# A change to a kernel

A Trainium2 kernel in Tile. Each change is traced through the code before it is run; then its result is given, and at the end why.

## The inputs

From the reference program:

~~~python
D_MODEL = 1024
BATCH = 1
SEQ = 512
DEPTH = 1
HG_HEADS = 4
HG_DK = 128
HG_DV = 128
HG_WIDTH = HG_HEADS * HG_DK
HG_CHUNK = 64
DA_HEADS = 4
DA_HEAD = 64
DA_VDIM = 2 * DA_HEAD
DA_QK_WIDTH = DA_HEADS * 2 * DA_HEAD
DA_WIDTH = DA_HEADS * DA_VDIM
Q_BLOCK = 128
ROPE_THETA = 10000.0
N_GROUPS = 4
EXPERTS_PER_GROUP = 8
N_EXPERTS = N_GROUPS * EXPERTS_PER_GROUP
TOP_K = 2
D_FF_EXPERT = 512
MOE_BLOCK = 128
EPS = 1e-6
IN_COLS = 4 * HG_WIDTH + 2 * DA_QK_WIDTH + DA_WIDTH + 2 * D_MODEL
N_MEM = 256
RMS_EPS = 1e-6
RW_HEADS = 8
RW_HEAD_DIM = 64
RW_WIDTH = RW_HEADS * RW_HEAD_DIM
RW_DECAY_LORA = 64
RW_AAA_LORA = 64
RW_GATE_LORA = 128
RW_GN_EPS = 64e-5
DSA_HEADS = 8
DSA_HEAD_DIM = 64
DSA_WIDTH = DSA_HEADS * DSA_HEAD_DIM
DSA_KV_RANK = 128
IDX_HEADS = 4
IDX_DIM = 64
IDX_TOPK_MAX = 256
X_HEADS = 4
X_HEAD_DIM = 256
X_WIDTH = X_HEADS * X_HEAD_DIM
N_EXPERTS_2 = N_GROUPS * EXPERTS_PER_GROUP
TOP_K_INNER = 2
D_EXPERT = 512
MOE_BLOCK_2 = 256
RW_COLS = sum(RW_SIZES)
def setup_inputs(seed=0):
    out = dict(first_inputs(seed))
    for name, value in second_inputs(seed + 1).items():
        if name != "x":
            out[name + "_2"] = value
    return out
def setup_inputs(seed=0):
    import zlib
    import numpy as np
    out = dict(_drawn_inputs(seed))
    spreads = {}
    factors = {'rw_w2_2': 5.525,
     'rw_a0_2': 3.102,
     'rw_k_k_2': 4.039,
     'rw_k_a_2': 3.235,
     'rw_ln_w_2': 3.67,
     'rw_ln_b_2': 5.35,
     'kv_norm_2': 5.374,
     'b_gate_2': 8.0,
     'norm_cross_2': 6.153,
     'norm_mem_2': 7.185,
     'b_router_g_2': 50.6,
     'b_router_e_2': 31.152,
     'norm_final_2': 7.755,
     'norm_ffn_2': 8.0}
    for name, (base, spread) in spreads.items():
        noise = np.random.default_rng([zlib.crc32(name.encode()), seed]).standard_normal(out[name].shape)
        drawn = base * np.exp(spread * noise) if base else spread * noise
        out[name] = jnp.asarray(drawn.astype(out[name].dtype))
    for name, factor in factors.items():
        out[name] = (out[name] * factor).astype(out[name].dtype)
    return out
~~~

## The kernel

This version passes the check below. Parts that the changes do not touch are left out, as marked.

~~~python
from contextlib import ExitStack
import math
import numpy as np
import concourse.bass as bass
import concourse.tile as tile
from concourse import mybir
import concourse._compat as _compat
def _quiet(msg, *args, **kwargs):
    pass
_compat.warn_once_per_call_stack = _quiet
_compat.log.warn_once_per_call_stack = _quiet
try:
# ... lines 13 to 17 left out
BF = mybir.dt.bfloat16
# ... lines 19 to 22 left out
AX = mybir.AxisListType
PSUM = bass.MemoryType.PSUM
T = 512
D = 1024
# ... lines 27 to 31 left out
def _blocks(w, n_list):
    return [_slots(w, k, n) for n in n_list for k in range(0, w.shape[0] // 128, 4)]
# ... lines 34 to 47 left out
class Pack:
    def __init__(self):
        self.parts, self.at, self.n = [], {}, 0
    def add(self, name, a):
        self.at[name] = (self.n, a.shape[1])
        self.n += a.shape[1]
        self.parts.append(a)
    def array(self):
        return np.ascontiguousarray(np.concatenate(self.parts, axis=1), dtype=np.float32)
def prep(inp):
    g = {k: np.asarray(v) for k, v in inp.items()}
    A = {}
# ... lines 60 to 62 left out
    s = _blocks(w, order)
    s += _blocks(g["w_branch_da"][0], [0, 512])
    s += _blocks(g["w_branch_hg"][0], [0, 512])
    s += _blocks(g["w_out"][0], [0, 512])
# ... lines 67 to 77 left out
    qn, kn = g["da_q_norm"][0], g["da_k_norm"][0]
    sw = lambda v: np.concatenate([v[32:], v[:32]])
    A["rows1"] = np.concatenate([qn, kn, sw(qn), sw(kn), g["da_lambda"][0].reshape(-1)]).reshape(1, -1)
    w = g["w_in_2"][0]
    misc = np.concatenate([w[:, 1536:1792], w[:, 2432:2688]], axis=1)
    s = _blocks(misc, [0])
# ... lines 84 to 94 stand in the diff
    s += _blocks(g["w_co_2"][0], [0, 512])
    A["wd2"] = np.stack(s)
    A["wr2"], A["br2"] = _router(g, "w_router_g_2", "w_router_e_2", "b_router_g_2", "b_router_e_2")
    if "w_e_gate_2" in g:
        A["wm2"] = _experts(g["w_e_gate_2"][0], g["w_e_up_2"][0], g["w_e_down_2"][0])
    p2 = Pack()
    for nm in ("norm_mix_2", "shift_mu_2", "rw_w0_2", "rw_a0_2", "rw_k_k_2", "rw_k_a_2", "rw_ln_w_2", "rw_ln_b_2",
               "b_gate_2", "norm_cross_2", "norm_mem_2", "norm_ffn_2"):
        p2.add(nm, _cols(g[nm][0]))
    p2.add("rw_r_k_2", _cols(g["rw_r_k_2"][0].reshape(-1)))
# ... lines 105 to 107 left out
    A["lora"] = np.concatenate([g["rw_w2_2"][0], g["rw_a2_2"][0]], axis=0)
    A["g2"] = np.ascontiguousarray(g["rw_g2_2"][0])
    wuk = g["w_uk_2"][0].transpose(1, 2, 0).reshape(4, 128, 128).transpose(1, 0, 2).reshape(128, 512)
    A["wukv"] = np.ascontiguousarray(np.concatenate([wuk, g["w_uv_2"][0].reshape(128, 512)], axis=1))
    pos = np.arange(T, dtype=np.float32)
# ... lines 113 to 116 left out
    rope = np.concatenate([cs, cs, -sn, sn], axis=1)
    A["rope"] = np.ascontiguousarray(rope.reshape(4, 128, 128).transpose(1, 0, 2).reshape(128, 512))
    c = Pack()
    c.add("ident", np.eye(128, dtype=np.float32))
# ... lines 121 to 133 left out
    c2.add("bd64", np.kron(np.eye(2, dtype=np.float32), np.ones((64, 64), np.float32)))
    m = np.concatenate([i64[None, :] > i64[:, None], i64[None, :] >= i64[:, None]], axis=1).astype(np.float32)
    c2.add("mgram", np.tile(m, (2, 1)))
# ... lines 137 to 139 left out
class Net:
    def __init__(self, tc, ins, out, at, dump=None):
        self.tc, self.nc, self.I, self.out, self.at = tc, tc.nc, ins, out, at
# ... lines 143 to 149 left out
    def split(self, hi, lo, src, scale=None, lo_eng=None):
# ... lines 151 to 157 left out
    def persistent(self):
# ... lines 159 to 165 left out
        self.dram = es.enter_context(tc.tile_pool(name="dram", bufs=1, space=bass.MemoryType.DRAM))
# ... lines 167 to 171 left out
    def col(self, t, table, name):
        o, n = self.at[table][name]
        return t[:, o:o + n]
    def bank(self, tag, shape=(128, 512), bufs=1, dt=F32):
        if tag == "a":
            self.nbank = (self.nbank + 1) % len(self.bset)
            tag, bufs = self.bset[self.nbank], 1
        return self.ps.tile(list(shape), dt, name="ps_" + tag, tag=tag, bufs=bufs)
    def banks(self, *tags):
        self.bset, self.nbank = tags, -1
    def _norm_tile(self, x, out, wk, junk=None):
        nc = self.nc
        ss = wk.tile([128, 2], F32, name="nrm_s", bufs=4)
        nc.scalar.activation(out if junk is None else junk, x, AF.Square, accum_out=ss[:, 0:1])
# ... lines 186 to 209 left out
    def _norm_tp(self, xs, gain, hi, lo):
        nc = self.nc
        w = len(xs) * 128
        for k0 in (0, 4):
            banks = [self.bank("a") for _ in range(4)]
            for t, x in enumerate(xs):
                for k, b in enumerate(banks, k0):
                    nc.tensor.transpose(b[:, t * 128:(t + 1) * 128], x[:, k * 128:(k + 1) * 128], self.c("ident"))
# ... lines 218 to 221 left out
    def tok_sums(self, b, sq, c, ind):
        g = ind.shape[1]
        for t in range(4):
            self.nc.tensor.matmul(b[:, t, c:c + g], sq[:, t * 128:(t + 1) * 128], ind, start=True, stop=True)
    def tok_spread(self, r, c, g):
        b = self.bank("a")
        for t in range(4):
            for i in range(g):
                w = 128 // g
                o = b[i * w:(i + 1) * w, t * 128:(t + 1) * 128]
                x = r[:, t, c + i:c + i + 1].to_broadcast([128, w])
                if i == 0:
                    self.nc.tensor.transpose(o, x, self.c("ident"))
                else:
                    self.nc.tensor.matmul(o, x, self.c("ident"), start=True, stop=True)
        return b
    def wslot(self, src, pool, tag="wslot"):
        n = src.shape[1] // 512
# ... lines 240 to 245 left out
    def ahead(self, n):
        while self.todo and len(self.ready) < n:
# ... lines 248 to 253 left out
            self.ready.append(self.wslot(self.todo.pop(0), *p))
    def next(self):
        self.ahead(1)
        return self.ready.pop(0)
    def row(self):
        if not self.cur:
# ... lines 260 to 268 stand in the diff
            wl = wk.tile([128, 512], F32R, name="wl", bufs=split_bufs)
            with self.tc.high_priority():
                self.split(wh, wl, raw)
            st, sp = k == 0, k == nk - 1
            ah, al = [a[k] if isinstance(a, list) else a[:, k, :] for a in act]
            for j, b in enumerate(banks):
                c = slice(j * 128, (j + 1) * 128)
                if mode == "T":
                    self.mm3(b[:, :ah.shape[1]], (wh[:, c], wl[:, c]), (ah, al), st, sp)
                else:
                    self.mm3(b, (ah[:, c], al[:, c]), (wh, wl), st, sp)
        for j, b in enumerate(banks):
            evac(j, b)
    def dense1(self, rings, late):
        tc, nc, I = self.tc, self.nc, self.I
        es = ExitStack()
        A = es.enter_context(tc.tile_pool(name="d1a", bufs=1))
        ex = ExitStack()
        B = ex.enter_context(tc.tile_pool(name="d1b", bufs=1, side="right"))
        wk = es.enter_context(tc.tile_pool(name="d1w", bufs=1))
        self.plan(halves(I["wd1"], 0, 27), [es.enter_context(tc.tile_pool(name="ring1", bufs=2))])
        k4 = lambda shape: B.tile(shape, F32, name="k4", bufs=2)
        k2 = lambda shape: wk.tile(shape, F32, name="k2", bufs=3)
        k3 = lambda shape: B.tile(shape, F32, name="k3", bufs=4)
        big = lambda tag, shape=(128, 4, 512), dt=F32: B.tile(list(shape), dt, name=tag, tag=tag)
        dense = lambda nk, act, mode, evac: self.dense(nk, act, mode, evac, wk, split_bufs=3)
        xin = big("C", (128, 4, D))
        for t in range(4):
            nc.sync.dma_start(xin[:, t, :], I["x"][t])
        nc.scalar.dma_start(self.c("ident"), I["consts"][:, 0:128])
# ... lines 299 to 304 left out
        col = lambda nm: self.col(cols, "cols1", nm)
        ident = self.c("ident")
        hT = [A.tile([128, 8, 512], F32R, name="hT%d" % i) for i in range(2)]
# ... lines 308 to 319 left out
        tmp = big("gt3", (128, 2048))
# ... lines 321 to 338 left out
        cc = tmp[:, 1024:1536].rearrange("p (t i d) -> p t i d", t=4, i=2)
# ... lines 340 to 367 left out
        dgn = A.tile([128, 128], BF, name="dgn")
        nc.vector.tensor_copy(dgn, self.c("negdiag"))
        idb = A.tile([128, 128], BF, name="idb")
# ... lines 371 to 377 left out
        nc.scalar.activation(ss, ss, AF.Sqrt, scale=1.0 / 64, bias=self.eps)
        rr = A.tile([128, 4, 2, 8], F32, name="da_rr")
# ... lines 380 to 399 left out
        for h in range(4):
            vh = dv[:, :, h * 128:(h + 1) * 128]
            aT = B.tile([128, 4, 512], F32, name="aT", bufs=2)
            for i in range(4):
                n = (i + 1) * 128
                qs = slice(i * 128, n)
                st = wk.tile([128, 8], F32, name="da_st", bufs=4)
                ps = []
                for m in range(2):
# ... lines 409 to 415 left out
                    nc.scalar.activation(pe[:, :n], b[:, :n], AF.Exp, scale=0.125, bias=st[:, 2 + m:3 + m],
                                         accum_out=st[:, 4 + m:5 + m])
# ... lines 418 to 439 left out
        nc.scalar.activation(r, b, AF.Sqrt, scale=1.0 / 128, bias=self.eps)
# ... lines 441 to 447 left out
        th = big("D")
# ... lines 449 to 469 left out
        for h in range(4):
            v4 = lambda t: t.rearrange("p (c t) -> p c t", t=64)
# ... lines 472 to 488 left out
        S = B.tile([128, 4, 128], F32, name="hgS", bufs=2)
        nc.vector.memset(S, 0.0)
        for m in range(4):
# ... lines 492 to 497 left out
            sc = k2([128, 4, 64])
# ... lines 499 to 504 left out
            for p in range(2):
                r = slice(p * 64, (p + 1) * 64)
                c = slice(m * 128 + p * 64, m * 128 + p * 64 + 64)
                So = S
                if 2 * m + p < 7:
# ... lines 510 to 512 left out
                    S = B.tile([128, 4, 128], F32, name="hgS", bufs=2)
# ... lines 514 to 536 left out
        gt = {}
# ... lines 538 to 550 left out
        mx = [A.tile([128, 8, 512], F32R, name="hT%d" % i, tag="hT%d" % i) for i in range(2)]
# ... lines 552 to 601 left out
                nc.tensor.transpose(b[:, t * 128:(t + 1) * 128], self.acc[:, t, k * 128:(k + 1) * 128], self.c("ident"))
# ... lines 603 to 620 left out
    def moe(self, W, ring, memory=False):
        tc, nc = self.tc, self.nc
        es = ExitStack()
        L = es.enter_context(tc.tile_pool(name="moe", bufs=1))
        acc, cm, br, rs, lps, gain = self.acc, self.cm, self.br, self.rs, self.lps, self.gain
        cget = lambda nm: self.col(cm, "constsm", nm)
        ident, iota, pidx = self.c("ident"), cget("iota"), cget("pidx")
# ... lines 628 to 633 left out
        xgs = lambda: self.late.tile([128, 8, 256], F32, name="xg", tag="xg")
# ... lines 635 to 678 left out
        rk = L.tile([128, 3, 4, 2], F32, name="rk")
# ... lines 680 to 721 left out
        def scat(sid):
            S = L.tile([128, 512], F32R, name="S", bufs=2)
# ... lines 724 to 726 left out
        def ffn(xg, c0, halves, gr, S):
# ... lines 728 to 744 left out
            hT = L.tile([128, 4, 128], F32, name="hidT", bufs=2)
# ... lines 746 to 765 left out
        def extra():
# ... lines 767 to 771 left out
            with tc.For_i(0, n):
# ... lines 773 to 792 left out
                xg = xgs()
# ... lines 794 to 805 left out
        def keys_values():
# ... lines 807 to 815 left out
            for v in range(2):
                for i in range(2):
                    banks = [self.bank("a") for _ in range(2)]
                    for k in range(8):
                        raw = self.row()
                        wh = L.tile([128, 512], F32R, name="S", bufs=2)
# ... lines 822 to 839 left out
        xg = None
        for p in range(16):
# ... lines 842 to 868 left out
            if p % 2 == 0:
# ... lines 870 to 876 left out
                xg = xgs()
                gather(oh, 256, xg)
            if p == 0:
                krow = L.tile([128, 2, 512], F32, name="krow")
                for j in range(2):
                    b = self.bank("a", bufs=4)
                    for t in range(4):
                        nc.tensor.transpose(b[:, t * 128:(t + 1) * 128], key[:, t, j:j + 1].to_broadcast([128, 128]), ident)
                    nc.scalar.activation(krow[:, j, :], b, AF.Copy)
            c0 = (p % 2) * 128
            if p % 2 == 0:
                gcs = []
                for q in range(2):
                    b = self.bank("d3", (128, 4))
# ... lines 891 to 898 left out
                    gcs.append(gc)
# ... lines 900 to 902 left out
            S = scat(sid)
# ... lines 904 to 911 left out
            ffn(xg, c0, [half(0), half(1)], gc, S)
# ... lines 913 to 915 left out
        return [W[2 * p + e, i] for p in range(16) for i in range(6) for e in range(2)]
    def dense2(self):
        tc, nc, I = self.tc, self.nc, self.I
        es = ExitStack()
# ... lines 920 to 929 stand in the diff
        nc.scalar.dma_start(cols, I["cols2"])
        col = lambda nm: self.col(cols, "cols2", nm)
        cst2 = A.tile([128, 256], F32, name="cst2")
        nc.scalar.dma_start(cst2, I["consts2"])
        bd64 = self.col(cst2, "consts2", "bd64")
        mgram = self.col(cst2, "consts2", "mgram")
        hT = [big("hT%d" % i, (128, 8, 512), F32R) for i in range(2)]
        xn = big("X2", (128, 4, D))
        self._norm4([self.acc[:, t, :] for t in range(4)], [xn[:, t, :] for t in range(4)], wk)
        self._norm_tp([xn[:, t, :] for t in range(4)], col("norm_mix_2"), hT[0], hT[1])
        xd = self.dram.tile([128, 4, D], F32, name="xd")
        nc.scalar.dma_start(xd, self.acc)
        lora = big("lora", (128, 512))
        nc.scalar.dma_start(lora, I["lora"])
        X4 = big("X4", (128, 2048))
        kvn = X4[:, 1600:1728]
        r2 = I["rows2"]
        nc.gpsimd.dma_start(kvn, bass.AP(tensor=r2.tensor, offset=r2.offset, ap=[[0, 128], [1, 128]]))
# ... lines 948 to 959 stand in the diff
            nc.scalar.activation(dst, b, AF.Copy, scale=omu[:, j:j + 1])
            nc.vector.scalar_tensor_tensor(dst[:, 1:512], b[:, 0:511], mu[:, j:j + 1], dst[:, 1:512],
                                           op0=ALU.mult, op1=ALU.add)
        D1 = big("pT", (128, 2048))
# ... lines 964 to 966 left out
        xw = big("xw", (128, 512))
        xg = A.tile([128, 512], F32, name="xg")
        def ev_misc(j, b):
            if j < 2:
                shifted((xw, xg)[j], b, 12 + j)
# ... lines 972 to 981 stand in the diff
        hs = A.tile([128, 4, 8], F32, name="hs")
        pair = bd64[:, 0:128:64]
        bn = self.bank("a", (128, 4, 8))
        for p in range(4):
            sq = k2([128, 512])
# ... lines 987 to 1040 stand in the diff
                sp = k2([128, 512])
                nc.vector.tensor_tensor(v4(sp), BK[:, p, :, s, :], Pc[:, p, :, None].broadcast_to([128, 8, 64]), op=ALU.mult)
                b = self.bank("a", (128, 4, 128))
# ... lines 1044 to 1088 stand in the diff
        for u in range(2):
            for e in range(2):
                p0 = u * 64 + e * 32
                s0 = (u * 2 + e) * 32
                for m in range(4):
                    for x, Zx in ((0, Zt), (1, Z)):
                        if x == 0 and e == 1:
                            continue
                        nc.sync.dma_start(Zx[p0:p0 + 32, m, :, e * 32:e * 32 + 32],
                                          xsd[s0 + m * 8:s0 + m * 8 + 8, x].rearrange("y s t -> s y t"))
        for m in range(4):
            for u in range(2):
                lo, up = slice(u * 64, u * 64 + 32), slice(u * 64 + 32, u * 64 + 64)
                b = self.bank("a", (128, 8, 32))
                for h in range(8):
                    nc.tensor.matmul(b[up, h, :], GB[lo, m, h, 32:64], Zt[lo, m, h, 0:32], start=True, stop=True,
                                     tile_position=(u * 64, u * 64 + 32))
                vt = k2([128, 8, 32])
                nc.vector.tensor_copy(vt[up], b[up])
                b = self.bank("a", (128, 8, 32))
                for h in range(8):
# ... lines 1110 to 1122 stand in the diff
                                 skip_group_check=True)
            if c:
                for q in range(4):
                    nc.tensor.matmul(b[r, 2 * q:2 * q + 2, :].rearrange("p h n -> p (h n)"), AR[:, q, c, 0, :], So[:, q, :],
                                     start=False, stop=False, skip_group_check=True)
            R = k2([128, 8, 64])
# ... lines 1129 to 1133 left out
            U = k2([128, 8, 64])
            nc.vector.tensor_copy(U[r, 0:4], b[r, 0:4])
            nc.scalar.activation(U[r, 4:8], b[r, 4:8], AF.Copy)
            bs = self.bank("a", (128, 4, 64))
            if c < 7:
                if c:
                    for e in range(2):
                        x = slice(e * 64, e * 64 + 64)
                        nc.gpsimd.tensor_tensor(Sn[x, :, x], So[x, :, x], Pc[x, :, c:c + 1].broadcast_to([64, 4, 64]),
                                                op=ALU.mult)
                for h in range(8):
                    o = bs[(h % 2) * 64:(h % 2) * 64 + 64, h // 2, :]
                    nc.tensor.matmul(o, BKt[1][r, m, h * 64:(h + 1) * 64], Vt[r, m, h * 64:(h + 1) * 64],
                                     start=(h < 2), stop=False, skip_group_check=True)
                for h in range(8):
                    o = bs[(h % 2) * 64:(h % 2) * 64 + 64, h // 2, :]
                    nc.tensor.matmul(o, BKt[0][r, m, h * 64:(h + 1) * 64], U[r, h, :], start=False, stop=False,
                                     skip_group_check=True)
                for e in range(2):
                    x = slice(e * 64, e * 64 + 64)
                    if c:
                        nc.vector.tensor_add(Sn[x, :, x], Sn[x, :, x], bs[x])
                    else:
                        nc.vector.tensor_copy(Sn[x, :, x], bs[x])
            yp = self.bank("a", (128, 4, 64))
            for h in range(8):
                o = yp[(h % 2) * 64:(h % 2) * 64 + 64, h // 2, :]
                nc.tensor.matmul(o, Vt[r, m, h * 64:(h + 1) * 64], GK[r, m, h, 64:128], start=(h < 2), stop=False,
# ... lines 1162 to 1170 left out
        ya = big("X2", (128, 2, 4, 512), F32R)
# ... lines 1172 to 1183 left out
        nc.scalar.activation(gs, bn, AF.Sqrt, scale=1.0 / 64, bias=e64)
        nc.vector.reciprocal(gs, gs)
        for p in range(4):
# ... lines 1187 to 1195 left out
            self.split(ya[:, 0, p, :], ya[:, 1, p, :], rn)
# ... lines 1197 to 1199 left out
        for k in range(8):
            raw = self.row()
            wh = wk.tile([128, 512], F32R, name="wh", bufs=3)
            wl = wk.tile([128, 512], F32R, name="wl", bufs=3)
            self.split(wh[:, 0:260], wl[:, 0:260], raw[:, 0:260])
            st, sp = k == 0, k == 7
            self.mm3(bk, (wh[:, 0:128], wl[:, 0:128]), (hT[0][:, k, :], hT[1][:, k, :]), st, sp)
            for t in range(4):
                c = slice(t * 128, (t + 1) * 128)
                o, l, r = bc[t // 2][:, t % 2, :], (hT[0][:, k, c], hT[1][:, k, c]), (wh[:, 128:260], wl[:, 128:260])
                nc.tensor.matmul(o, l[0], r[0], start=(st and t % 2 == 0), stop=False, skip_group_check=True)
# ... lines 1211 to 1213 left out
        for t in range(4):
            nc.scalar.activation(ckw[:, t, :], bc[t // 2][:, t % 2, 0:128], AF.Copy)
            nc.scalar.activation(wix[:, t, :], bc[t // 2][:, t % 2, 128:132], AF.Copy, scale=1.0 / 16)
        dgn = X4[:, 1728:1792].bitcast(BF)
        nc.vector.tensor_copy(dgn, self.c("negdiag"))
        idb = X4[:, 1792:1856].bitcast(BF)
        nc.vector.tensor_copy(idb, ident)
        cN = X4[:, 0:512].rearrange("p (t n) -> p t n", t=4)
        cT = X4[:, 512:1024]
        bias = X4[:, 1024:1600].bitcast(BF)
        cs = A.tile([128, 2, 4], F32, name="cs")
        sq = k3([128, 512])
        for t in range(4):
            nc.scalar.activation(sq[:, 0:128], ckw[:, t, :], AF.Square, accum_out=cs[:, 0, t:t + 1])
        nc.scalar.activation(cs[:, 0, :], cs[:, 0, :], AF.Sqrt, scale=1.0 / 128, bias=self.eps)
        nc.vector.reciprocal(cs[:, 1, :], cs[:, 0, :])
        for t in range(4):
            nc.vector.scalar_tensor_tensor(cN[:, t, :], ckw[:, t, :], cs[:, 1, t:t + 1], kvn, op0=ALU.mult, op1=ALU.mult)
        b = self.bank("d0")
        for t in range(4):
# ... lines 1234 to 1243 stand in the diff
                nc.tensor.matmul(b[:, :n], qix[r, h // 2, i * 128:n], kix[r, :n], start=True, stop=True)
                rl = k3([128, 512])
                nc.scalar.activation(rl[:, :n], b[:, :n], AF.Relu)
                if h == 0:
                    nc.vector.tensor_scalar(sc[:, :n], rl[:, :n], wix[:, i, 0:1], 0.0, op0=ALU.mult, op1=ALU.add)
                else:
                    nc.vector.scalar_tensor_tensor(sc[:, :n], rl[:, :n], wix[:, i, h:h + 1], sc[:, :n],
# ... lines 1251 to 1257 stand in the diff
                nc.vector.max(m8, sc[:, :n])
                nc.vector.match_replace(sc[:, :n], m8, sc[:, :n], -3.0e38)
# ... lines 1260 to 1270 stand in the diff
            nc.tensor.matmul(b, wuk[r, h // 2, :], qT[r, h // 2, :], start=True, stop=True)
            ql = big("lora" if h % 2 else "xw", (128, 512))
            nc.scalar.activation(ql, b, AF.Copy, scale=0.125)
            return ql
        pT = big("pT")
        qn = latent(0)
        for h in range(8):
            ql = qn
            bo_ = self.bank("d3")
            for i in range(4):
                n = (i + 1) * 128
                qs = slice(i * 128, n)
                b = self.bank("d%d" % (i % 2))
                nc.tensor.matmul(b[:, :n], ql[:, qs], cT[:, :n], start=True, stop=False)
                nc.tensor.matmul(b[:, :n], idb, dgn if i == 0 else bias[:, bo[i]:bo[i] + n], start=False, stop=True)
                st = wk.tile([128, 4], F32, name="st", bufs=4)
                nc.vector.reduce_max(st[:, 0:1], b[:, :n], axis=AX.X)
                nc.vector.tensor_scalar(st[:, 1:2], st[:, 0:1], -1.0, None, op0=ALU.mult)
                pe = k3([128, 512])
                nc.scalar.activation(pe[:, :n], b[:, :n], AF.Exp, bias=st[:, 1:2], accum_out=st[:, 2:3])
                nc.vector.reciprocal(st[:, 3:4], st[:, 2:3])
                nc.vector.tensor_scalar(pe[:, :n], pe[:, :n], st[:, 3:4], None, op0=ALU.mult)
                b = self.bank("d2")
                for j in range(i + 1):
                    nc.tensor.transpose(b[:, j * 128:(j + 1) * 128], pe[:, j * 128:(j + 1) * 128], ident)
                nc.scalar.activation(pT[:, i, :n], b[:, :n], AF.Copy)
                for j in range(i + 1):
                    nc.tensor.matmul(bo_[:, qs], cN[:, j, :], pT[:, i, j * 128:(j + 1) * 128], start=(j == 0), stop=(j == i))
                if i == 0 and h < 7:
                    qn = latent(h + 1)
            r = slice((h % 2) * 64, (h % 2) * 64 + 64)
            ol = k3([128, 512])
            nc.scalar.activation(ol, bo_, AF.Copy)
# ... lines 1304 to 1328 stand in the diff
                a = self.acc[:, j, i * 512:(i + 1) * 512]
                nc.vector.tensor_add(a, a, b)
            dense(8, mx, "N", ev_o)
        es.close()
    def cross(self, rings, late):
        tc, nc, I = self.tc, self.nc, self.I
        es = ExitStack()
        A = es.enter_context(tc.tile_pool(name="xa", bufs=1))
        rings([I["wd2"][j] for j in range(36, 44)])
        ex = ExitStack()
        B = ex.enter_context(tc.tile_pool(name="xb", bufs=1, side="right"))
        k2 = lambda shape: A.tile(shape, F32, name="k2", bufs=4)
        ident = self.c("ident")
# ... lines 1342 to 1344 left out
        col = lambda nm: self.col(cols, "cols2", nm)
        hT = [A.tile([128, 8, 512], F32R, name="hT0"), B.tile([128, 8, 512], F32R, name="hT1")]
        qx = B.tile([128, 8, 512], F32, name="qx")
        qn = qx.rearrange("p (t u) n -> p t (u n)", t=4)
        self._norm4([self.acc[:, t, :] for t in range(4)], [qn[:, t, :] for t in range(4)], A)
        self._norm_tp([qn[:, t, :] for t in range(4)], col("norm_cross_2"), hT[0], hT[1])
# ... lines 1351 to 1359 left out
        for i in range(2):
            self.dense(8, hT, "T", lambda j, b: nc.scalar.activation(qx[:, 4 * i + j, :], b, AF.Copy), A, split_bufs=3)
            oT.append(A.tile([128, 2, 4, 512], F32R, name="oT%d" % i, tag="hT0" if i else "oT"))
            for h in range(2 * i, 2 * i + 2):
                pT = B.tile([128, 2, 512], F32, name="xpT", bufs=2)
                for g in range(2):
# ... lines 1366 to 1370 left out
                    st = A.tile([128, 4, 2], F32, name="st", bufs=4)
# ... lines 1372 to 1374 left out
                    for u in range(2):
                        nc.scalar.activation(pe[:, u, :], b[:, u, :], AF.Exp, scale=1.0 / 16, bias=st[:, 1, u:u + 1],
                                             accum_out=st[:, 2, u:u + 1])
# ... lines 1378 to 1401 left out
    def final(self):
        tc, nc, I = self.tc, self.nc, self.I
        with tc.tile_pool(name="fin", bufs=1) as A:
# ... lines 1405 to 1418 left out
def net(tc, I, out, at, dump=None):
    N = Net(tc, I, out, at, dump)
    N.persistent()
    def rings(es, n, table, name, first, mid=[]):
        pre = es.enter_context(tc.tile_pool(name="route", bufs=1, side="right"))
        o, w = at[table][name]
        N.route_load(pre, I["wr%d" % n], I["br%d" % n], I[table][:, o:o + w])
        p = [es.enter_context(tc.tile_pool(name="ringx", bufs=2, side="right")),
             es.enter_context(tc.tile_pool(name="ringy", bufs=NRING, side="right"))]
# ... lines 1428 to 1457 left out
    A = prep(inputs)
    at = A.pop("_at")
    nc = _bacc.Bacc("TRN2", target_bir_lowering=False, num_devices=1)
    I = {}
# ... lines 1462 to 1465 left out
        I[name] = nc.dram_tensor("in_%s_dram" % name, a.shape, mybir.dt.from_np(a.dtype), kind="ExternalInput").ap()
# ... lines 1467 to 1471 left out
~~~

## The check

Each version is built for the chip and then run in the instruction-level simulator with its race detector on. The run must end, and the outputs must be finite and agree with the reference within bounds. A version can fail by a data race, a semaphore race, a deadlock, NaN or inf, wrong values, a read of memory that it has not written, or a refusal by the build. The simulator fills memory that was never written with NaN and refuses most reads of bytes that still belong to an earlier tile. Tile gives a tile its slot at its first write; tiles of one tag take their slots in the order in which the code first writes them, while other ready work may be reordered; a deadlock over slots is found when the kernel is built.

## Change 1, to the kernel above

~~~diff
--- before.py
+++ after.py
@@ -84,11 +84,9 @@
     ck = np.concatenate([w[:, 2688:2752], w[:, 2688:2752], w[:, 2304:2432], w[:, 2752:2756]], axis=1)
     ck = np.concatenate([ck, np.zeros((D, 252), np.float32)], axis=1)
     s += _blocks(ck, [0])
-    s = s[:2] + _blocks(w, [0, 512, 1024]) + s[2:] + _blocks(w, [1792])
-    wpb = _blocks(g["w_proj_b_2"][0], [0, 512])
-    s += _blocks(w, [2756, 3268, 3780, 4292])
-    s += wpb
+    s = s[:2] + _blocks(w, [512, 0, 1024]) + s[2:] + _blocks(w, [1792, 2756, 3268, 3780, 4292])
     s += _blocks(g["w_proj_a_2"][0], [0, 512])
+    s += _blocks(g["w_proj_b_2"][0], [0, 512])
     s += _blocks(g["w_out_2"][0], [0, 512])
     s += _blocks(g["w_ckv_2"][0], [0, 512, 1024, 1536])
     s += _blocks(g["w_cq_2"][0], [0, 512])
@@ -260,9 +258,9 @@
             t = self.next()
             self.cur = [t[:, k, :] for k in range(t.shape[1])]
         return self.cur.pop(0)
-    def dense(self, nk, act, mode, evac, wk, split_bufs=4, nt=4):
+    def dense(self, nk, act, mode, evac, wk, split_bufs=4, nt=4, pre="d"):
         nc = self.nc
-        banks = [self.bank("d%d" % j) for j in range(4 if mode == "T" else nt)]
+        banks = [self.bank(pre + str(j)) for j in range(4 if mode == "T" else nt)]
         for k in range(nk):
             raw = self.row()
             wh = wk.tile([128, 512], F32R, name="wh", bufs=split_bufs)
@@ -920,10 +918,10 @@
         A = es.enter_context(tc.tile_pool(name="d2a", bufs=1))
         wk = es.enter_context(tc.tile_pool(name="d2w", bufs=1))
         self.plan(halves(I["wd2"], 0, 28), [es.enter_context(tc.tile_pool(name="ring2", bufs=2))])
-        k2 = lambda shape, dt=F32: wk.tile(shape, dt, name="k2", bufs=5)
+        k2 = lambda shape, dt=F32: wk.tile(shape, dt, name="k2", bufs=4)
         k3 = lambda shape, dt=F32: wk.tile(shape, dt, name="k3", bufs=3)
         big = lambda tag, shape=(128, 4, 512), dt=F32: A.tile(list(shape), dt, name=tag, tag=tag)
-        dense = lambda nk, act, mode, evac: self.dense(nk, act, mode, evac, wk, split_bufs=3)
+        dense = lambda nk, act, mode, evac, pre="d": self.dense(nk, act, mode, evac, wk, split_bufs=3, pre=pre)
         ident = self.c("ident")
         n = sum(v[1] for v in self.at["cols2"].values())
         cols = A.tile([128, n], F32, name="cols2")
@@ -948,12 +946,13 @@
         uk = A.tile([128, 2, 4, 128], F32, name="uk")
         nc.scalar.dma_start(uk, I["wukv"].rearrange("p (a h n) -> p a h n", a=2, h=4))
         wuk, wuv = uk[:, 0], uk[:, 1].rearrange("p h n -> p (h n)")
-        cc = A.tile([128, 42], F32, name="cc2")
-        omu, hw0, ha0, oka, hbg = cc[:, 0:14], cc[:, 14:18], cc[:, 18:22], cc[:, 22:26], cc[:, 26:42]
+        cc = A.tile([128, 46], F32, name="cc2")
+        omu, hw0, ha0, oka, hbg, hka = cc[:, 0:14], cc[:, 14:18], cc[:, 18:22], cc[:, 22:26], cc[:, 26:42], cc[:, 42:46]
         nc.vector.tensor_scalar(omu, col("shift_mu_2"), -1.0, 1.0, op0=ALU.mult, op1=ALU.add)
         nc.vector.tensor_scalar(hw0, col("rw_w0_2"), 0.5, None, op0=ALU.mult)
         nc.vector.tensor_scalar(ha0, col("rw_a0_2"), 0.5, None, op0=ALU.mult)
-        nc.vector.tensor_scalar(oka, col("rw_k_a_2"), -1.0, 1.0, op0=ALU.mult, op1=ALU.add)
+        nc.vector.tensor_scalar(hka, col("rw_k_a_2"), 0.5, None, op0=ALU.mult)
+        nc.vector.tensor_scalar(oka, hka, -1.0, 1.0, op0=ALU.mult, op1=ALU.add)
         nc.vector.tensor_scalar(hbg, col("b_gate_2"), 0.5, None, op0=ALU.mult)
         mu = col("shift_mu_2")
         def shifted(dst, b, j):
@@ -972,10 +971,8 @@
             else:
                 nc.scalar.activation(qix[:, j - 2, :], b, AF.Copy)
         dense(8, hT, "T", ev_misc)
-        rkv = [big("r"), big("k"), big("v")]
-        for i in range(3):
-            dense(8, hT, "T", lambda j, b, i=i: shifted(rkv[i][:, j, :], b, 4 * i + j))
-        rr, kr, vr = rkv
+        rr, kr, vr = big("r"), big("k"), big("v")
+        dense(8, hT, "T", lambda j, b: shifted(kr[:, j, :], b, 4 + j))
         AR = self.acc.rearrange("p t n -> p (t n)").rearrange("p (q c s n) -> p q c s n", q=4, c=8, s=2)
         BK = big("X2", (128, 4, 8, 2, 64))
         v4 = lambda t: t.rearrange("p (c t) -> p c t", t=64)
@@ -987,54 +984,104 @@
             nc.scalar.activation(sq, kr[:, p, :], AF.Square, scale=col("rw_k_k_2")[:, p:p + 1])
             self.tok_sums(bn, sq, 2 * p, pair)
         nc.scalar.activation(hs, bn, AF.Sqrt)
-        nc.vector.tensor_scalar(hs, hs, 1e-12, None, op0=ALU.max)
+        nc.vector.tensor_scalar(hs, hs, 1e-12, 2.0, op0=ALU.max, op1=ALU.mult)
         nc.vector.reciprocal(hs, hs)
-        for p in range(4):
-            b = self.tok_spread(hs, 2 * p, 2)
-            nc.vector.scalar_tensor_tensor(AR[:, p, :, 0, :], v4(kr[:, p, :]), col("rw_k_k_2")[:, p:p + 1], v4(b),
-                                           op0=ALU.mult, op1=ALU.mult)
         nc.scalar.activation(xw[0:64], xw[0:64], AF.Tanh)
         nc.scalar.activation(xg, xg, AF.Tanh, scale=0.5)
-        nc.vector.tensor_scalar(xg, xg, 0.5, 0.5, op0=ALU.mult, op1=ALU.add)
         hc = -0.5 * math.exp(-0.5)
         Pc = A.tile([128, 4, 8], F32, name="Pc")
-        Vt = big("Vt")
+        tmp = big("GG1", (128, 4, 2, 512))
         for p in range(4):
             pc = slice(p * 128, (p + 1) * 128)
             b = self.bank("a")
             nc.tensor.matmul(b, lora[0:64, pc], xw[0:64], start=True, stop=True)
-            ld = k2([128, 512])
+            ld = tmp[:, p, 0]
             nc.scalar.activation(ld, b, AF.Tanh, scale=0.5, bias=hw0[:, p:p + 1])
-            nc.vector.tensor_scalar(ld, ld, hc, hc, op0=ALU.mult, op1=ALU.add)
             b = self.bank("a")
             nc.tensor.matmul(b, lora[64:128, pc], xw[64:128], start=True, stop=True)
-            aa = k2([128, 512])
-            nc.scalar.activation(aa, b, AF.Tanh, scale=0.5, bias=ha0[:, p:p + 1])
-            nc.vector.tensor_scalar(aa, aa, 0.5, 0.5, op0=ALU.mult, op1=ALU.add)
+            th = tmp[:, p, 1]
+            nc.scalar.activation(th, b, AF.Tanh, scale=0.5, bias=ha0[:, p:p + 1])
+            nc.gpsimd.tensor_scalar(ld, ld, hc, hc, op0=ALU.mult, op1=ALU.add)
             cum = k2([128, 512])
             nc.vector.tensor_tensor_scan(cum, self.c("reset"), ld, 0.0, op0=ALU.mult, op1=ALU.add)
             nc.vector.tensor_sub(ld, cum, ld)
             nc.scalar.activation(ld, ld, AF.Exp)
+            nc.scalar.activation(AR[:, p, :, 1, :], v4(cum), AF.Exp)
+            nc.scalar.activation(cum, cum, AF.Exp, scale=-1.0)
+            b = self.tok_spread(hs, 2 * p, 2)
             kkn = AR[:, p, :, 0, :]
-            nc.vector.tensor_tensor(BK[:, p, :, 0, :], kkn, v4(aa), op=ALU.mult)
-            nc.vector.scalar_tensor_tensor(kkn, kkn, -1.0, v4(ld), op0=ALU.mult, op1=ALU.mult)
-            e = k2([128, 512])
-            nc.scalar.activation(e, cum, AF.Exp)
-            nc.vector.tensor_copy(Pc[:, p, :], v4(e)[:, :, 63])
-            nc.gpsimd.tensor_mul(AR[:, p, :, 1, :], v4(rr[:, p, :]), v4(e))
-            nc.scalar.activation(cum, cum, AF.Exp, scale=-1.0)
-            nc.vector.tensor_scalar(aa, aa, col("rw_k_a_2")[:, p:p + 1], oka[:, p:p + 1], op0=ALU.mult, op1=ALU.add)
-            nc.vector.tensor_mul(aa, aa, kr[:, p, :])
+            nc.vector.scalar_tensor_tensor(kkn, v4(kr[:, p, :]), col("rw_k_k_2")[:, p:p + 1], v4(b),
+                                           op0=ALU.mult, op1=ALU.mult)
+            nc.vector.scalar_tensor_tensor(BK[:, p, :, 0, :], v4(th), 1.0, kkn, op0=ALU.add, op1=ALU.mult)
+            nc.vector.scalar_tensor_tensor(kkn, kkn, -2.0, v4(ld), op0=ALU.mult, op1=ALU.mult)
             nc.gpsimd.tensor_mul(BK[:, p, :, 0, :], BK[:, p, :, 0, :], v4(cum))
-            nc.vector.tensor_mul(BK[:, p, :, 1, :], v4(aa), v4(cum))
-            nc.vector.scalar_tensor_tensor(aa, rr[:, p, :], col("rw_r_k_2")[:, p:p + 1], aa, op0=ALU.mult, op1=ALU.mult)
+            nc.vector.tensor_scalar(th, th, hka[:, p:p + 1], oka[:, p:p + 1], op0=ALU.mult, op1=ALU.add)
+            nc.vector.tensor_mul(kr[:, p, :], th, kr[:, p, :])
+            nc.vector.tensor_mul(BK[:, p, :, 1, :], v4(kr[:, p, :]), v4(cum))
+        nc.vector.tensor_copy(Pc, AR[:, :, :, 1, 63])
+        GB = big("GG0", (128, 4, 8, 128))
+        sysd = self.dram.tile([128, 32, 32], F32, name="sysd")
+        def gram(Gx, ms, s, x):
+            w = (x.stop - x.start) * 64
+            y = slice(x.start * 64, x.stop * 64)
+            n = len(ms)
+            bs = [self.bank("a", (128, n, 4, w)) for _ in range(2)]
+            for i, m in enumerate(ms):
+                for q in range(4):
+                    for hp in range(2):
+                        r = slice(hp * 64, hp * 64 + 64)
+                        for u in range(2):
+                            c = 2 * m + u
+                            nc.tensor.matmul(bs[hp][u * 64:u * 64 + 64, i, q, :], BK[r, q, c, s, :],
+                                             AR[r, q, c, x, :].rearrange("p s n -> p (s n)"), start=True, stop=True)
+            for hp in range(2):
+                gv = Gx[:, ms[0]:ms[0] + n].rearrange("p m (q e) n -> p m q e n", e=2)[:, :, :, hp, y]
+                nc.vector.tensor_tensor(gv, bs[hp], mgram[:, None, None, y].broadcast_to([128, n, 4, w]), op=ALU.mult)
+        for m in (0, 2):
+            gram(GB, (m, m + 1), 0, slice(0, 1))
+        for u in range(2):
+            for e in range(2):
+                p0 = u * 64 + e * 32
+                s0 = (u * 2 + e) * 32
+                for m in range(4):
+                    nc.sync.dma_start(sysd[s0 + m * 8:s0 + m * 8 + 8].rearrange("y s t -> s y t"),
+                                      GB[p0:p0 + 32, m, :, e * 32:e * 32 + 32])
+        Lsy, Xs = big("S", (128, 32, 32)), big("qT", (128, 2, 32, 32))
+        nc.sync.dma_start(Lsy, sysd)
+        nc.gpsimd.memset(Xs, 0.0)
+        nc.gpsimd.memset(Xs[:, 0].rearrange("p t s -> p (t s)")[:, 0:1024:33], 1.0)
+        for u in range(31):
+            tm = wk.tile([128, 256], F32, name="tm", bufs=1)
+            tv = tm[:, :(31 - u) * (u + 1)].rearrange("p (t s) -> p t s", s=u + 1)
+            sh = [128, 31 - u, u + 1]
+            nc.vector.tensor_tensor(tv, Lsy[:, u, u + 1:32, None].broadcast_to(sh),
+                                    Xs[:, 0, u, None, 0:u + 1].broadcast_to(sh), op=ALU.mult)
+            nc.vector.tensor_add(Xs[:, 0, u + 1:32, 0:u + 1], Xs[:, 0, u + 1:32, 0:u + 1], tv)
+        nc.vector.tensor_copy(Xs[:, 1], Xs[:, 0].rearrange("p t s -> p s t"))
+        xsd = self.dram.tile([128, 2, 32, 32], F32, name="xsd")
+        nc.sync.dma_start(xsd, Xs)
+        Vt = big("Vt")
+        dense(8, hT, "T", lambda j, b: shifted(rr[:, j, :], b, j))
+        dense(8, hT, "T", lambda j, b: shifted(vr[:, j, :], b, 8 + j))
+        nc.vector.tensor_scalar(xg, xg, 0.5, 0.5, op0=ALU.mult, op1=ALU.add)
+        for p in range(4):
+            pc = slice(p * 128, (p + 1) * 128)
+            nc.gpsimd.tensor_mul(AR[:, p, :, 1, :], AR[:, p, :, 1, :], v4(rr[:, p, :]))
+            rk = k2([128, 512])
+            nc.vector.scalar_tensor_tensor(rk, rr[:, p, :], col("rw_r_k_2")[:, p:p + 1], kr[:, p, :],
+                                           op0=ALU.mult, op1=ALU.mult)
             b = self.bank("a", (128, 4, 128))
             for m in range(4):
                 nc.tensor.transpose(b[:, m, :], vr[:, p, m * 128:(m + 1) * 128], ident)
             nc.scalar.activation(Vt[:, :, pc], b, AF.Copy)
             b = self.bank("a")
-            nc.tensor.matmul(b, bd64, aa, start=True, stop=True)
+            nc.tensor.matmul(b, bd64, rk, start=True, stop=True)
             nc.vector.tensor_mul(vr[:, p, :], vr[:, p, :], b)
+        GK = big("GG1", (128, 4, 8, 128))
+        for m in range(4):
+            gram(GK, (m,), 1, slice(0, 2))
+        for m in (0, 2):
+            gram(GB, (m, m + 1), 0, slice(1, 2))
         BKt = [big("r"), big("k")]
         for p in range(4):
             for s in range(2):
@@ -1044,45 +1091,6 @@
                 for m in range(4):
                     nc.tensor.transpose(b[:, m, :], sp[:, m * 128:(m + 1) * 128], ident)
                 nc.scalar.activation(BKt[s][:, :, p * 128:(p + 1) * 128], b, AF.Copy)
-        GB = big("hT0", (128, 4, 8, 128))
-        GK = big("hT1", (128, 4, 8, 128))
-        sysd = self.dram.tile([128, 32, 32], F32, name="sysd")
-        for s, Gx in ((0, GB), (1, GK)):
-            for m in range(4):
-                bs = [self.bank("a", (128, 4, 128)) for _ in range(2)]
-                for q in range(4):
-                    for hp in range(2):
-                        r = slice(hp * 64, hp * 64 + 64)
-                        for u in range(2):
-                            c = 2 * m + u
-                            nc.tensor.matmul(bs[hp][u * 64:u * 64 + 64, q, :], BK[r, q, c, s, :],
-                                             AR[r, q, c, :, :].rearrange("p s n -> p (s n)"), start=True, stop=True)
-                for hp in range(2):
-                    gv = Gx[:, m].rearrange("p (q e) n -> p q e n", e=2)[:, :, hp, :]
-                    nc.vector.tensor_tensor(gv, bs[hp], mgram[:, None, :].broadcast_to([128, 4, 128]), op=ALU.mult)
-            if s == 0:
-                for u in range(2):
-                    for e in range(2):
-                        p0 = u * 64 + e * 32
-                        s0 = (u * 2 + e) * 32
-                        for m in range(4):
-                            nc.sync.dma_start(sysd[s0 + m * 8:s0 + m * 8 + 8].rearrange("y s t -> s y t"),
-                                              GB[p0:p0 + 32, m, :, e * 32:e * 32 + 32])
-        LX = big("X2", (128, 3, 32, 32))
-        Lsy, Xs = LX[:, 0], LX[:, 1:3]
-        nc.sync.dma_start(Lsy, sysd)
-        nc.vector.memset(Xs, 0.0)
-        nc.vector.memset(Xs[:, 0].rearrange("p t s -> p (t s)")[:, 0:1024:33], 1.0)
-        for u in range(31):
-            tm = k2([128, 512])
-            tv = tm[:, :(31 - u) * (u + 1)].rearrange("p (t s) -> p t s", s=u + 1)
-            sh = [128, 31 - u, u + 1]
-            nc.vector.tensor_tensor(tv, Lsy[:, u, u + 1:32, None].broadcast_to(sh),
-                                    Xs[:, 0, u, None, 0:u + 1].broadcast_to(sh), op=ALU.mult)
-            nc.vector.tensor_add(Xs[:, 0, u + 1:32, 0:u + 1], Xs[:, 0, u + 1:32, 0:u + 1], tv)
-        nc.vector.tensor_copy(Xs[:, 1], Xs[:, 0].rearrange("p t s -> p s t"))
-        xsd = self.dram.tile([128, 2, 32, 32], F32, name="xsd")
-        nc.sync.dma_start(xsd, Xs)
         Zs = big("X2", (128, 2, 4, 8, 64))
         Zt, Z = Zs[:, 0], Zs[:, 1]
         nc.gpsimd.memset(Z, 0.0)
@@ -1110,13 +1118,12 @@
                     nc.tensor.matmul(b[lo, h, :], vt[up, h, :], Z[up, m, h, 32:64], start=True, stop=True,
                                      tile_position=(u * 64 + 32, u * 64))
                 nc.vector.tensor_copy(Z[lo, m, :, 32:64], b[lo])
-        S = [A.tile([128, 4, 128], F32, name="rwS%d" % i) for i in range(2)]
-        for i in range(2):
-            nc.gpsimd.memset(S[i], 0.0)
+        S = big("S", (128, 2, 4, 128))
+        nc.gpsimd.memset(S, 0.0)
         for c in range(8):
             m, u = divmod(c, 2)
             r = slice(u * 64, u * 64 + 64)
-            So, Sn = S[c % 2], S[1 - c % 2]
+            So, Sn = S[:, c % 2], S[:, 1 - c % 2]
             b = self.bank("a", (128, 8, 64))
             for h in range(8):
                 nc.tensor.matmul(b[r, h, :], GK[r, m, h, 0:64], Vt[r, m, h * 64:(h + 1) * 64], start=(h == 0), stop=False,
@@ -1234,10 +1241,10 @@
             nc.tensor.transpose(b[:, t * 128:(t + 1) * 128], cN[:, t, :], ident)
         nc.scalar.activation(cT, b, AF.Copy)
         bo = {1: 0, 2: 256, 3: 640}
-        scs = big("gt3")
+        scs = [None, wk.tile([128, 256], F32, name="sc1"), big("xw", (128, 512)), big("lora", (128, 512))]
         for i in range(1, 4):
             n = (i + 1) * 128
-            sc = scs[:, i]
+            sc = scs[i]
             for h in range(4):
                 r = slice((h % 2) * 64, (h % 2) * 64 + 64)
                 b = self.bank("d%d" % h)
@@ -1251,7 +1258,7 @@
                                                    op0=ALU.mult, op1=ALU.add)
         for i in range(1, 4):
             n = (i + 1) * 128
-            sc = scs[:, i]
+            sc = scs[i]
             nc.vector.tensor_add(sc[:, i * 128:n], sc[:, i * 128:n], self.c("negdiag"))
             m8 = wk.tile([128, 8], F32, name="m8", bufs=2)
             for _ in range(16):
@@ -1260,11 +1267,6 @@
             nc.vector.tensor_scalar(bias[:, bo[i]:bo[i] + n], sc[:, :n], -2.0e38, NEG, op0=ALU.is_gt, op1=ALU.mult)
         qT = big("qT")
         dense(8, hT, "T", lambda j, b: nc.scalar.activation(qT[:, j, :], b, AF.Copy))
-        gt = []
-        for i in range(4):
-            gt.append(big("gt%d" % i))
-            dense(8, hT, "T", lambda j, b, i=i: nc.scalar.activation(
-                gt[i][:, j, :], b, AF.Tanh, scale=0.5, bias=hbg[:, 4 * i + j:4 * i + j + 1]))
         def latent(h):
             r = slice((h % 2) * 64, (h % 2) * 64 + 64)
             b = self.bank("d2")
@@ -1304,25 +1306,30 @@
             b = self.bank("d2")
             nc.tensor.matmul(b[r, :], wuv[:, h * 64:(h + 1) * 64], ol, start=True, stop=True)
             nc.scalar.activation(qT[r, h // 2, :], b[r, :], AF.Copy)
+        gg = [big("GG%d" % i, (128, 8, 512)) for i in range(2)]
+        gt = [gg[i // 2][:, 4 * (i % 2):4 * (i % 2) + 4, :] for i in range(4)]
+        for i in range(4):
+            dense(8, hT, "T", lambda j, b, i=i: nc.scalar.activation(
+                gt[i][:, j, :], b, AF.Tanh, scale=0.5, bias=hbg[:, 4 * i + j:4 * i + j + 1]), "a")
+        for i in range(2):
+            def ev_a(j, b, i=i):
+                g = gt[i][:, j, :]
+                nc.vector.scalar_tensor_tensor(g, g, 1.0, b, op0=ALU.add, op1=ALU.mult)
+            dense(4, (ya[:, 0], ya[:, 1]), "T", ev_a, "a")
         yb = [big("pT", dt=F32R), big("X4", dt=F32R)]
         for j in range(4):
             self.split(yb[0][:, j, :], yb[1][:, j, :], qT[:, j, :])
+        mx = [big("hT%d" % i, (128, 8, 512), F32R) for i in range(2)]
         for i in range(2):
             def ev_b(j, b, i=i):
-                g = gt[2 + i][:, j, :]
-                nc.vector.scalar_tensor_tensor(g, g, 1.0, b, op0=ALU.add, op1=ALU.mult)
-            dense(4, yb, "T", ev_b)
-        mx = [big("hT%d" % i, (128, 8, 512), F32R) for i in range(2)]
-        for i in range(2):
-            def ev_a(j, b, i=i):
                 c = 4 * i + j
                 t = k2([128, 512])
-                nc.vector.scalar_tensor_tensor(t, gt[i][:, j, :], 1.0, b, op0=ALU.add, op1=ALU.mult)
-                nc.gpsimd.tensor_add(t, t, gt[2 + i][:, j, :])
+                nc.vector.scalar_tensor_tensor(t, gt[2 + i][:, j, :], 1.0, b, op0=ALU.add, op1=ALU.mult)
+                nc.gpsimd.tensor_add(t, t, gt[i][:, j, :])
                 nc.scalar.activation(mx[0][:, c, :], t, AF.Copy, scale=0.5)
                 nc.vector.scalar_tensor_tensor(mx[1][:, c, :], t, 0.5, mx[0][:, c, :].bitcast(F32),
                                                op0=ALU.mult, op1=ALU.subtract)
-            dense(4, (ya[:, 0], ya[:, 1]), "T", ev_a)
+            dense(4, yb, "T", ev_b)
         nc.scalar.dma_start(self.acc, xd)
         for i in range(2):
             def ev_o(j, b, i=i):
~~~

### Trace

1. Hunks in order.
- prep: the weight stream becomes misc, k (512), r (0), v (1024), ck, q, four gate blocks, proj_a, proj_b, out.
- `dense`: new `pre`; banks come from `self.bank(pre + str(j))`.
- dense2 head: `k2` bufs 5 to 4; the lambda forwards `pre`.
- `cc` grows to 46 columns; new `hka`; `oka` is built from `hka`.
- Only the k dense runs early.
- Decay loop: `hs` doubled, `tmp` on tag GG1, `kr` rewritten in place, `Pc` read from `AR`; `gram` added, `GB` on GG0; the solve moves up with `Lsy` on tag S, `Xs` on tag qT, `tm` of 256 columns; the r and v denses follow; `GK` on GG1.
- The old gram and solve blocks are removed.
- `S` becomes one tile on tag S.
- `scs` uses `sc1`, tag xw, tag lora.
- Gate denses leave their place before `latent`.
- Tail: gates on GG0/GG1 with prefix "a", proj_a before proj_b.

2. Does the weight order match the consumers? `dense` calls run misc, k, r, v, the ck loop, qT, gates 0 to 3, `ev_a` twice, `ev_b` twice, `ev_o` twice. The list is the same. Slots: 2+6+2+2+8+2+2+4 = 28, equal to `halves(I["wd2"], 0, 28)`. The mu columns are 4+j for k, j for r and 8+j for v, as before.

3. Is the algebra unchanged? Let a = 0.5(th+1) and ka = `rw_k_a_2`.
- `hs` = 1/(2·max(norm,1e-12)), so `kkn` = kk/2.
- BK0 = (th+1)·kk/2 = a·kk, then times exp(-cum).
- `kkn`·(-2)·ld = -kk·ld.
- th·hka+oka = th·ka/2 + 1 - ka/2; the old value a·ka+1-ka expands to the same.
- `kkn` reads `kr[:, p, :]` before `tensor_mul(kr[:, p, :], th, kr[:, p, :])` overwrites it, and the Square loop is earlier.
- `AR[:, p, :, 1, :]` holds exp(cum); `Pc` copies column 63 before the GpSimd multiply by `rr`.
- `rk` = rr·r_k·kr', the old `aa`.
- Tail: gt[i] = (g_a+1)·proj_a, t = (g_b+1)·proj_b + gt[i], halved.
All terms agree.

4. Are the new operands legal? The changed GpSimd ops touch `tmp`, `AR`, `BK`, `cum`, `rr`, `Xs`, `S`, `t` and `gt`, all SBUF. Each VectorE op takes at most one PSUM input (`v4(b)`, `bs[hp]`, `b`). The `xg` sigmoid affine moves later and runs once; its consumer is in left-out lines after 1162, later still.

5. `gram` by hand. Call (GB,(0,1),0,slice(0,1)): w=64, n=2, banks (128,2,4,64) = 512 fp32, one bank. Call (GK,(3,),1,slice(0,2)): w=128, n=1, 512 again, c = 6, 7. Row halves hp=0 and hp=1 go to different tiles, so different row tiles write different banks. Every matmul has start and stop, with no accumulation. `sysd` reads GB columns e·32 to e·32+32, at most 64, written by the first two calls. Columns 64:128 come from the slice(1,2) calls after `AR` s=1 is complete. `tv` needs (31-u)(u+1): 31 at u=0, 256 at u=15, 31 at u=30, which fits 256.

6. Do tag lifetimes cycle?
- S: `Lsy` ends with the solve, and the state tile follows.
- qT: `Xs` ends with the `xsd` DMA, before `qT`.
- GG1: `tmp`, `GK`, `gg[1]` in sequence; GG0: `GB`, `gg[0]`.
- r, k: `BKt` follows the last reads of `rr` and `kr` in the `rk` loop.
- X2: `BK` ends in the `BKt` loop; `Zs` waits on that only.
- xw, lora: the original tiles end in the decay loop; `scs[2]` and `scs[3]` end at the `bias` writes; `latent` comes after. `sc1` needs n=256 and has 256.
- `hT` is now not replaced before `mx` and lives until the gate denses.
- `k2`: one live tile per trip in the new loops; `R` and `U` are two. Left-out lines 1172 to 1195 may hold more.
No cycle shows in SBUF.

7. SBUF growth. GG0 and GG1 add 32 KiB, S adds 4 KiB, `tm` and `sc1` 2 KiB. gt0 to gt3 (32 KiB), rwS (4 KiB) and one `k2` slot (2 KiB) go. The net is near zero.

8. Which PSUM tags does prefix "a" give? `bank` begins `if tag == "a":` and only then maps through `self.bset`. With pre="a" the tags are "a0", "a1", "a2", "a3", which skip that branch and go straight to `self.ps.tile(..., tag=tag, bufs=1)`. Each tag owns a slot of (128,512) fp32, 2 KiB, one bank. The Trainium skill, page "PSUM — Partial Sum Buffer", gives 8 banks per partition. Tags d0 to d3 are printed and take four. Four banks remain for the rotation that `bank("a")` draws from.

9. Are a0 to a3 new tags or the rotation's own? `self.ps` is the persistent pool. `_norm_tp` asks for four `bank("a")` tiles at once, so `bset` likely has at least four tags there. If that set were four names other than d0 to d3 and a0 to a3, the total would be 12 banks and the build would refuse. If it is a0 to a3, the total stays 8. The calls of `banks` that give `bset` its tags are left out, so the printed lines show no overflow. The printed form, d0 to d3 beside a rotation called "a", leaves a0 to a3 as consistent with 8 banks.

10. With shared names, can the gates deadlock? Attention uses only d0 to d3 (`bo_` d3, `latent` d2). The gate denses take a0 to a3 after it in code order. Earlier users of the rotation (`yp`, `bn`) are read out before. Each dense evacuates all four banks before the next allocation needs them. Gate evacuation needs GG0 and GG1, freed at the end of the recurrence, which depends on nothing later. `wh`/`wl` rotate over 3 slots in code order: qT dense, then gates, with no attention dependence. `mx[0]` waits for the gate denses to release `hT`, and they precede `ev_b`.

11. Removed waits. `GB`/`GK` on hT0/hT1 in the old text are gone, and `LX` on X2 no longer waits for `BK`. `AR` aliases `self.acc`; the save `dma_start(xd, self.acc)` reads the same tile, so the first write to `AR` is ordered behind it by tile tracking. The `sysd` and `xsd` round trips are DRAM pool tiles, tracked likewise. `Xs` is fully set by the GpSimd memset; the second memset writes the same tile and is ordered behind the first by tile tracking, and VectorE reads wait on both.

12. Weighing. No certain fault appears. Open risks: a PSUM overflow if a0 to a3 are new names, SBUF near its limit, and `k2` at 4 slots in left-out lines. The riskiest new access is `sysd` reading the half-written `GB`, closed by `gram(GB, (m, m + 1), 0, slice(0, 1))` covering columns 0:64 for all four m. The forecast is a pass.

Verdict before the run: it passes the check (chance of passing: 66 in 100).

### Result

The version passed the check.

## Why change 1 passed

A near version failed with a data race:

~~~text
PsumBankConflict: PSUM bank conflict (core 0): PE WRITE(ps_a2_8065) and the earlier PE WRITE(ps_a2_8065) both use PSUM bank 2, partitions 0-31, and nothing orders them: the earlier instruction is PE instruction #4409 and engine PE is only synchronized with PE instructions through #4399. PSUM collision: two Tensor Engine matmuls from different row tiles (stationary operands at SBUF partitions 0 and 64, tiling mode 64x64) write the same PSUM bank quadrant (partitions 0-63 and 0-63) without ordering. The PE array runs different row tiles of one tiling mode concurrently; on trn2 this is NRT error 1004 (PSUM_COLLISION) at 4 or more fp32 columns per matmul and silently wrong sums at 1-2 columns.
[cut]
~~~

From that version to this one (the hunks that bear on the fault; one other is left out):

~~~diff
--- before.py
+++ after.py
@@ -1022,20 +1022,22 @@
         GB = big("GG0", (128, 4, 8, 128))
         sysd = self.dram.tile([128, 32, 32], F32, name="sysd")
-        def gram(Gx, m, s, x, n):
+        def gram(Gx, ms, s, x):
             w = (x.stop - x.start) * 64
-            bs = [self.bank("a", (128, n, w)) for _ in range(8 // n)]
-            for h in range(8):
-                q, hp = divmod(h, 2)
-                r = slice(hp * 64, hp * 64 + 64)
-                for u in range(2):
-                    c = 2 * m + u
-                    nc.tensor.matmul(bs[h // n][u * 64:u * 64 + 64, h % n, :], BK[r, q, c, s, :],
-                                     AR[r, q, c, x, :].rearrange("p s n -> p (s n)"), start=True, stop=True)
-            for i, b in enumerate(bs):
-                y = slice(x.start * 64, x.stop * 64)
-                nc.vector.tensor_tensor(Gx[:, m, i * n:(i + 1) * n, y], b,
-                                        mgram[:, None, y].broadcast_to([128, n, w]), op=ALU.mult)
-        for m in range(4):
-            gram(GB, m, 0, slice(0, 1), 8)
+            y = slice(x.start * 64, x.stop * 64)
+            n = len(ms)
+            bs = [self.bank("a", (128, n, 4, w)) for _ in range(2)]
+            for i, m in enumerate(ms):
+                for q in range(4):
+                    for hp in range(2):
+                        r = slice(hp * 64, hp * 64 + 64)
+                        for u in range(2):
+                            c = 2 * m + u
+                            nc.tensor.matmul(bs[hp][u * 64:u * 64 + 64, i, q, :], BK[r, q, c, s, :],
+                                             AR[r, q, c, x, :].rearrange("p s n -> p (s n)"), start=True, stop=True)
+            for hp in range(2):
+                gv = Gx[:, ms[0]:ms[0] + n].rearrange("p m (q e) n -> p m q e n", e=2)[:, :, :, hp, y]
+                nc.vector.tensor_tensor(gv, bs[hp], mgram[:, None, None, y].broadcast_to([128, n, 4, w]), op=ALU.mult)
+        for m in (0, 2):
+            gram(GB, (m, m + 1), 0, slice(0, 1))
         for u in range(2):
             for e in range(2):
@@ -1078,6 +1080,7 @@
         GK = big("GG1", (128, 4, 8, 128))
         for m in range(4):
-            gram(GK, m, 1, slice(0, 2), 4)
-            gram(GB, m, 0, slice(1, 2), 8)
+            gram(GK, (m,), 1, slice(0, 2))
+        for m in (0, 2):
+            gram(GB, (m, m + 1), 0, slice(1, 2))
         BKt = [big("r"), big("k")]
         for p in range(4):
~~~

The easiest place to break was the new `gram`. Its stationary operand `BK[r, q, c, s, :]` starts at SBUF partition 0 for hp=0 and 64 for hp=1, two row tiles, while the output partitions `u * 64:u * 64 + 64` depend on u alone. The rule, stated by the message and by the Trainium skill page "PSUM — Partial Sum Buffer": matmuls of different row tiles of one tiling mode must not write one bank and quadrant unordered.

The near version chose the bank as `bs[h // n]` with `q, hp = divmod(h, 2)`. For n=8 all eight heads share one bank; for n=4 each bank holds two heads of each hp. So h=0 and h=1 at u=0 both write partitions 0-63 of one tile, only at different columns. That matches "stationary operands at SBUF partitions 0 and 64" on `ps_a2_8065`. The pair is likely from `gram(GB, m, 0, slice(0, 1), 8)`; the message names no call.

This version writes `bs[hp][u * 64:u * 64 + 64, i, q, :]` into two tiles live together, one per row tile. It fills each bank by pairing m instead: 2·4·64 = 512 fp32, or 1·4·128 = 512 for `GK`. A chip run is not run.

The trace in hindsight. Step 5 decided it: "different row tiles write different banks" closes the fault the near version hit, though step 12 ranked the `sysd` read as riskier. Steps 9 and 10 rested on left-out lines (the setting of `bset`), as did step 4 on the consumer of `xg` and step 6 on `k2` use. The pass settles the three open doubts for the build and simulator: prefix "a" did not overflow PSUM, SBUF fits, and four `k2` slots do not deadlock. The name `ps_a2_8065` likely shows that a2 is one of the rotation's own tags.

To carry over. When small matmuls are repacked into PSUM banks, list for each bank the start partitions of the stationary operands that write it. Row tiles of one tiling mode that write the same output partitions with nothing ordering them need separate PSUM tiles, even at disjoint columns.
